# A change to a kernel

A Trainium2 kernel in raw Bass. Each change is traced through the code before it is run; then its result is given, and at the end why.

## The inputs

From the reference program:

~~~python
D_MODEL = 1024
BATCH = 1
SEQ = 512
DEPTH = 2
DEC_BATCH = 8
DEC_SEQ = 8
PAST_LEN = 4096
PAGE_SIZE = 128
N_META = 16
D_MIX = D_MODEL
D_A = D_MIX // 2
D_R = D_MIX - D_A
H_A = 4
DK = D_A // H_A
DV = D_A // H_A
CHUNK = 64
CONV_W = 4
NB_R = 8
BW_R = D_R // NB_R
C_RG = 8.0
D_FF = ((8 * D_MODEL // 3 + 127) // 128) * 128
D_IN = 4 * D_A + 2 * H_A + 2 * D_R
EPS = 1e-6
kernel_name = "hymba_deltanet_rglru_macaron_step"
_drawn_inputs = setup_inputs
def setup_inputs(seed: int = 0) -> dict:
    key = jax.random.key(seed)
    ks = iter(jax.random.split(key, 48))
    f32 = jnp.float32
    def nrm(shape, scale):
        return jax.random.normal(next(ks), shape, f32) * scale
    def gain(shape):
        return 1.0 + nrm(shape, 0.02)
    a_log = jnp.log(jax.random.uniform(next(ks), (DEPTH, H_A), f32, 1.0, 16.0))
    dtv = jnp.exp(jax.random.uniform(next(ks), (DEPTH, H_A), f32, math.log(1e-3), math.log(1e-1)))
    dt_bias = dtv + jnp.log(-jnp.expm1(-dtv))
    a_c = jax.random.uniform(next(ks), (DEPTH, D_R), f32, 0.9, 0.999)
    a_base = a_c ** (1.0 / C_RG)
    lru_lambda = jnp.log(a_base) - jnp.log1p(-a_base)
    return {
        'x_prompt': nrm((BATCH, SEQ, D_MODEL), 1.0),
        'x_sample': nrm((DEC_BATCH, DEC_SEQ, D_MODEL), 1.0),
        'state_delta': nrm((DEPTH, DEC_BATCH, H_A, DK, DV), 0.1),
        'state_delta_conv': nrm((DEPTH, DEC_BATCH, CONV_W - 1, 3 * D_A), 1.0),
        'state_lru': nrm((DEPTH, DEC_BATCH, D_R), 0.5),
        'state_lru_conv': nrm((DEPTH, DEC_BATCH, CONV_W - 1, D_R), 1.0),
        'meta_tokens': nrm((N_META, D_MODEL), 1.0),
        'norm_ffn1': gain((DEPTH, D_MODEL)),
        'w_ffn1_gate': nrm((DEPTH, D_MODEL, D_FF), D_MODEL ** -0.5),
        'w_ffn1_up': nrm((DEPTH, D_MODEL, D_FF), D_MODEL ** -0.5),
        'w_ffn1_down': nrm((DEPTH, D_FF, D_MODEL), D_FF ** -0.5),
        'norm_mix': gain((DEPTH, D_MODEL)),
        'w_in': nrm((DEPTH, D_MODEL, D_IN), D_MODEL ** -0.5),
        'conv_qkv': nrm((DEPTH, CONV_W, 3 * D_A), CONV_W ** -0.5),
        'a_log': a_log,
        'dt_bias': dt_bias,
        'norm_delta_out': gain((DEPTH, DV)),
        'conv_lru_w': nrm((DEPTH, CONV_W, D_R), CONV_W ** -0.5),
        'conv_lru_b': nrm((DEPTH, D_R), 0.01),
        'w_rgate': nrm((DEPTH, NB_R, BW_R, BW_R), BW_R ** -0.5),
        'b_rgate': nrm((DEPTH, D_R), 0.01),
        'w_igate': nrm((DEPTH, NB_R, BW_R, BW_R), BW_R ** -0.5),
        'b_igate': nrm((DEPTH, D_R), 0.01),
        'lru_lambda': lru_lambda,
        'w_out': nrm((DEPTH, D_MIX, D_MODEL), D_MIX ** -0.5),
        'norm_ffn2': gain((DEPTH, D_MODEL)),
        'w_ffn2_gate': nrm((DEPTH, D_MODEL, D_FF), D_MODEL ** -0.5),
        'w_ffn2_up': nrm((DEPTH, D_MODEL, D_FF), D_MODEL ** -0.5),
        'w_ffn2_down': nrm((DEPTH, D_FF, D_MODEL), D_FF ** -0.5),
        'norm_final': gain((D_MODEL,)),
    }
def setup_inputs(seed=0):
    import zlib
    import numpy as np
    out = dict(_drawn_inputs(seed))
    spreads = {}
    factors = {'norm_ffn1': 3.668,
     'norm_delta_out': 20.856,
     'b_rgate': 24.457,
     'b_igate': 8.0,
     'norm_ffn2': 5.239,
     'norm_final': 8.561}
    for name, (base, spread) in spreads.items():
        noise = np.random.default_rng([zlib.crc32(name.encode()), seed]).standard_normal(out[name].shape)
        drawn = base * np.exp(spread * noise) if base else spread * noise
        out[name] = __import__('jax').numpy.asarray(drawn.astype(out[name].dtype))
    for name, factor in factors.items():
        out[name] = (out[name] * factor).astype(out[name].dtype)
    return out
~~~

## The kernel

This version passes the check below. Parts that the changes do not touch are left out, as marked.

~~~python
from contextlib import ExitStack
import numpy as np
import concourse.bass as bass
from concourse import mybir
F32 = mybir.dt.float32
F32R = mybir.dt.float32r
ACT = mybir.ActivationFunctionType
ALU = mybir.AluOpType
P = 128
DEPTH, D, SEQ, N_META = 2, 1024, 512, 16
SEQS, SLEN = 8, 8
TP = N_META + SEQ
TS = SEQS * SLEN
# ... lines 14 to 18 left out
H, DK, DR = 4, 128, 512
# ... lines 20 to 25 left out
CH = [TS, P, P, P, P, TP - 4 * P]
T0 = [TP, 0, P, 2 * P, 3 * P, 4 * P]
NCH = len(CH)
LEVELS = [[2, 4]] + [[2, 4, 8, 16, 32, 64]] * 4 + [[2, 4, 8]]
# ... lines 30 to 34 left out
M_TRI, M_TRIS, M_GT, M_GTS, M_L1T, M_L2, M_L4, M_L8, M_L16, M_L32, M_L64, M_ID, M_ONE = range(13)
N_MASKS, IND = 13, slice(96, 104)
# ... lines 37 to 52 left out
def chunk_masks():
# ... lines 54 to 62 left out
    for s, at in LEVEL_MASK.items():
        m[at] = (row // (2 * s) == col // (2 * s)) & (row % (2 * s) >= s) & (col % (2 * s) < s)
    m[M_L1T] = (row // 2 == col // 2) & (col % 2 == 1) & (row % 2 == 0)
    m[M_ID] = row == col
# ... lines 67 to 69 left out
def build(nc, I, O):
# ... lines 71 to 75 left out
    with ctx:
# ... lines 77 to 79 left out
        with ExitStack() as st:
            y1, attn1, kdec1, vn1, r_s, v_new, o_s, qs = (
                sb(n, [P, H, P], F32, st) for n in ("y1", "attn1", "kdec1", "vn1", "r_s", "v_new", "o_s", "qs"))
            p_c, z_c = (sb(n, [P, H * P // 2], F32, st) for n in ("p_c", "z_c"))
# ... lines 84 to 96 left out
        mask = sb("mask", [P, N_MASKS, P])
# ... lines 98 to 117 left out
        with ExitStack() as st:
# ... lines 119 to 122 left out
            em, attn0, nt, z_m, y0 = (sb(n, [P, H, P], F32, st) for n in ("em", "attn0", "nt", "z_m", "y0"))
# ... lines 124 to 137 left out
        y_c, attn, kdec, vn_s = (y0, y1), (attn0, attn1), (kdec0, kdec1), (vn0, vn1)
        s0b = lt[:, :, :].rearrange("p a t -> p (a t)")[:, 0:2048].rearrange("p (h s d) -> p h s d", h=2, s=SEQS)
        vseg = cp[:, :, :].rearrange("p a t -> p (a t)")[:, 0:SEGS * P].rearrange("p (s d) -> p s d", s=SEGS)
        ks_t = acc[:, 0:4 * TS].rearrange("p (b k t) -> p b k t", b=2, k=2)
        pair = [ctx.enter_context(nc.psum_tensor(f"pair{n}", [P, 2, 512], F32)) for n in "ABCD"]
        PA0, PA1, PB0, PB1, PC0, PC1, PD0, PD1 = (pair[i // 2][:, i % 2, :] for i in range(8))
        w_loaded = [sem("w_loaded0"), sem("w_loaded1")]
        w_hi_done, w_lo_done, unit_done = (sem(n) for n in (
            "w_hi_done", "w_lo_done", "unit_done"))
        silu_done, prod_done, mid_hi_done, mid_done = (sem(n) for n in (
            "silu_done", "prod_done", "mid_hi_done", "mid_done"))
        h_hi_done, h_done, sq_hi_done, sq_done, ss_used = (sem(n) for n in (
            "h_hi_done", "h_done", "sq_hi_done", "sq_done", "ss_used"))
        rms_done, rstd_done, init_done = (sem(n) for n in (
            "rms_done", "rstd_done", "init_done"))
        x_loaded, gain_loaded, mask_loaded, small_loaded, s0a_loaded, s0b_loaded = (sem(n) for n in (
            "x_loaded", "gain_loaded", "mask_loaded", "small_loaded", "s0a_loaded", "s0b_loaded"))
        states_out, y_out, y_stored = (sem(n) for n in (
            "states_out", "y_out", "y_stored"))
        pad_done, conv_step, conv_done, kqv_done = (sem(n) for n in (
            "pad_done", "conv_step", "conv_done", "kqv_done"))
        wba_hi_done, wba_done, lg_done, lg_scaled, logit_done, kq_sq_done, kq_sum_done = (sem(n) for n in (
            "wba_hi_done", "wba_done", "lg_done", "lg_scaled", "logit_done", "kq_sq_done", "kq_sum_done"))
        tok_d, tok_a, gsum_done, gexp_done = (sem(n) for n in (
            "tok_d", "tok_a", "gsum_done", "gexp_done"))
        gelu_done, ri_done, lru_a, lru_d, silu_z_done = (sem(n) for n in (
            "gelu_done", "ri_done", "lru_a", "lru_d", "silu_z_done"))
        grhs_done, dt_done, em_done, emm_done, kq_done = (sem(n) for n in (
            "grhs_done", "dt_done", "em_done", "emm_done", "kq_done"))
        kt_done, vt_done, kdec_done, vscaled_done, nt_done, attn_done = (sem(n) for n in (
            "kt_done", "vt_done", "kdec_done", "vscaled_done", "nt_done", "attn_done"))
        y0_tmp, y0_done, z0_done, z_init, nz_done, p_done, zp_done, z_upd, zt_done, y_upd = (sem(n) for n in (
            "y0_tmp", "y0_done", "z0_done", "z_init", "nz_done", "p_done", "zp_done", "z_upd", "zt_done", "y_upd"))
        ks_done, qs_done, qs_scaled, r_done, zr_done, vnew_done, av_done, kv_done, s_done = (sem(n) for n in (
            "ks_done", "qs_done", "qs_scaled", "r_done", "zr_done", "vnew_done", "av_done", "kv_done", "s_done"))
        o_done, o_sq_done, o_step, o_rms_done, on_done, ot_done, og_done = (sem(n) for n in (
            "o_done", "o_sq_done", "o_step", "o_rms_done", "on_done", "ot_done", "og_done"))
        seg_done, kst_done, kstt_done, vseg_done, segkv_done, seg_s_done = (sem(n) for n in (
            "seg_done", "kst_done", "kstt_done", "vseg_done", "segkv_done", "seg_s_done"))
        oy_hi_done, oy_done = (sem(n) for n in (
            "oy_hi_done", "oy_done"))
        taken = [sem("taken" + n) for n in "ABCD"]
        block = ctx.enter_context(nc.Block())
# ... lines 181 to 186 stand in the diff
            return ap.unsqueeze(1).to_broadcast([ap.shape[0], n, ap.shape[1]])
        def cols(pr):
            return pair[pr][:, :, 0:HALF]
        def tiles(ap):
            return ap.rearrange("p (a t) -> p a t", a=2)
        def seq(ap, n=SEQS):
            return ap.rearrange("p (b t) -> p b t", b=n)
        def samples(buf, first, n):
            return seq(buf[:, SAMP0:PAD])[:, :, first:first + n]
        def xc(c):
            return s0a[:, :, :, :].rearrange("p h s d -> p (h s d)")[:, (c % 3) * T:(c % 3 + 1) * T]
        def head(t, n, m):
            return t[0:n, :, 0:m]
        def bank(b, n, m):
            return b[0:n, 0:H * m].rearrange("p (h m) -> p h m", h=H)
        def lower(ap, s):
            return ap.rearrange("p h (b t) -> p h b t", t=2 * s)[:, :, :, 0:s]
        def packed(b, n, s):
            return b[0:n, 0:H * n // 2].rearrange("p (h b t) -> p h b t", h=H, t=s)
        def tok_e(c, n, after):
            if c == 0:
                return e_gs[0:n, after * H:(after + 1) * H]
            if c == NCH - 1:
                return e_gt[0:n, after * H:(after + 1) * H]
            return e_g[0:n, after * 16 + (c - 1) * H:after * 16 + c * H]
        def seg_state(h, s):
            return (s0a if h < 2 else s0b)[:, h % 2, s, :]
        PARTS = ((P, slice(1, 5)), (CH[0], slice(0, 1)), (CH[5], slice(5, 6)))
        @block.sync
        def _(eng):
            for k in range(KT):
                eng.dma_start(x[:, k, :], I["xT"][k]).then_inc(x_loaded, 16)
            eng.sem_inc(w_lo_done, 2)
            def load(u, pairs, src, at, n):
                with eng.Fori(0, pairs) as it:
                    for s in range(2):
                        eng.wait_ge(w_lo_done, u + it * 2 + (s + 1))
                        eng.dma_start(w_raw[:, s, 0:n], src[at + it * 2 + s]).then_inc(w_loaded[s], 16)
            def ffn(l, f):
                u = l * U_LAYER + B_FFN[f]
                load(u, FA, I["wgu"], l * (4 * FT) + f * 2 * FT, KT * P)
                load(u + 2 * FA, KT // 2, I["wda"], l * (2 * KT) + f * KT, FA * P)
                load(u + (2 * FA + KT), FB, I["wgu"], l * (4 * FT) + (f * 2 * FT + 2 * FA), KT * P)
                load(u + (2 * FT + KT), KT // 2, I["wdb"], l * (2 * KT) + f * KT, FB * P)
            with eng.Fori(0, DEPTH) as l:
                ffn(l, 0)
                load(l * U_LAYER + B_MIX, U_MIX // 2, I["win"], l * U_MIX, KT * P)
                load(l * U_LAYER + B_OUT, U_OUT // 2, I["wout"], l * U_OUT, KT * P)
                ffn(l, 1)
            for k in range(KT):
                eng.wait_ge(y_out, k + 1)
                eng.dma_start(O["y"][k], x[:, k, :]).then_inc(y_stored, 16)
            eng.wait_ge(y_stored, 16 * KT)
            eng.wait_ge(states_out, DEPTH * 16 * 5)
        @block.gpsimd
        def _(eng):
            count = eng.alloc_register("awaited_count")
            def apart(sem, value):
                eng.reg_mov(count, value)
                eng.wait_ge(mask_loaded, 16)
                eng.wait_ge(sem, count)
            eng.dma_start(gain0[:, :], I["gain0"]).then_inc(gain_loaded, 16)
            eng.dma_start(mask[:, :, :], I["mask"]).then_inc(mask_loaded, 16)
            with eng.Fori(0, DEPTH) as l:
                eng.wait_ge(rstd_done, l * NORMS + 1)
                for dst, name in ((vec[:, :], "vec"), (w_ba[:, :], "wba"), (w_ri[:, :, :, :], "wri"),
                                  (conv_hist[:, :, :, :], "chist"), (lru_h0[:, :, :], "lru0")):
                    eng.dma_start(dst, I[name][l]).then_inc(small_loaded, 16)
                u = l * U_LAYER + B_MIX
                with eng.Fori(0, U_MIX // 2) as it:
                    for s in range(2):
# ... lines 258 to 264 stand in the diff
                def spread(c):
                    n = CH[c]
                    if c:
                        eng.wait_ge(dt_done, l * NCH + c)
                    tri = bh(mask[0:n, M_TRIS if c == 0 else M_TRI, 0:n], H)
                    eng.tensor_tensor(head(gr_hi, n, n), tri, bc(g_hi[0:n, c, :].bitcast(F32), n), ALU.mult)
                    eng.tensor_tensor(head(gr_lo, n, n), tri, bc(g_lo[0:n, c, :], n), ALU.mult).then_inc(grhs_done, 1)
                spread(0)
                apart(lru_d, l * (4 * LRU_D) + 4 * LRU_D + 1)
                eng.dma_start(s0a[:, :, :, :], I["s0"][l * 2]).then_inc(s0a_loaded, 16)
                eng.dma_start(s0b, I["s0"][l * 2 + 1]).then_inc(s0b_loaded, 16)
                eng.dma_start(O["conv"][l], conv_new[:, :, :]).then_inc(states_out, 16)
                eng.dma_start(O["lru"][l], lru_new[:, :, :]).then_inc(states_out, 16)
                spread(1)
                spread(2)
                apart(seg_s_done, l * H + H)
                eng.dma_start(O["ds"][l * 2], s0a[:, :, :, :]).then_inc(states_out, 16)
                eng.dma_start(O["ds"][l * 2 + 1], s0b).then_inc(states_out, 16)
                for c in range(3, NCH):
                    spread(c)
                apart(s_done, l * NCH + NCH)
                eng.dma_start(O["dp"][l], s_p[:, :, :]).then_inc(states_out, 16)
        @block.scalar
        def _(eng):
            eng.sem_inc(unit_done, 2)
            eng.sem_inc(ss_used, 2)
            eng.sem_inc(kqv_done, 1)
            def split(u, s, n):
                eng.wait_ge(w_loaded[s], u * 8 + (16 - 8 * s))
                eng.wait_ge(unit_done, u + 1)
                eng.activation(w_hi[:, s, 0:n], w_raw[:, s, 0:n], ACT.Copy).then_inc(w_hi_done, 1)
            def new_x(m, s, gain, nsq):
                eng.wait_ge(ss_used, nsq + 1)
                eng.activation(sq[:, s, :], x[:, m, :], ACT.Square)
                eng.activation(sq_hi[:, s, :], x[:, m, :], ACT.Square).then_inc(sq_hi_done, 1)
                eng.activation(h_hi[:, m, :], x[:, m, :], ACT.Copy, scale=gain).then_inc(h_hi_done, 1)
            def root(norm):
                eng.wait_ge(ss_used, norm * KT + (KT + 2))
                eng.activation(tiles(rms[:, :]), cols(3), ACT.Sqrt, bias=eps[:, 0:1], scale=1.0 / D).then_inc(rms_done, 1)
            def gate_up(u, ab, tg, n, prev):
                def gate(use, s):
                    eng.wait_ge(taken[s], use + 2)
                    eng.activation(silu_s[:, s, :], gate_s[:, s, :], ACT.Silu).then_inc(silu_done, 1)
                def up(t, k, s):
                    eng.wait_ge(prod_done, t + 1)
                    eng.activation(mid_hi[:, k, :], prod[:, s, :], ACT.Copy).then_inc(mid_hi_done, 1)
# ... lines 311 to 345 left out
            def mix(l, prev):
# ... lines 347 to 359 left out
                def w_ba_high():
                    eng.activation(w_ba_hi[:, :], w_ba[:, :], ACT.Copy).then_inc(wba_hi_done, 1)
# ... lines 362 to 371 left out
                def tok2():
                    eng.wait_ge(gsum_done, l + 1)
                    eng.activation(e_g[:, :], PD0[:, 0:32], ACT.Exp)
                    eng.activation(e_gs[0:CH[0], :], PD0[0:CH[0], 32:40], ACT.Exp)
                    eng.activation(e_gt[0:CH[5], :], PD0[0:CH[5], 40:48], ACT.Exp)
                    eng.activation(e_last[:, :], PD0[:, 48:48 + SUM_G], ACT.Exp).then_inc(gexp_done, 1)
# ... lines 378 to 408 left out
                    elif n < 22:
                        if n % 2:
                            evac_gate((n - 14) // 2)
                    else:
                        evac_z(n - 22)
                    if n == 14:
                        squares()
                    if n == 15:
                        tok1()
                    if n == 17:
                        tok2()
                    if n >= 18:
                        (lru_2 if n % 2 else lru_1)((n - 18) // 2)
                for c in range(NCH + 1):
                    if c < NCH:
                        decays(l, c)
                    if c:
                        scale_qs(l, c - 1)
                    if c < NCH:
                        first_z(l, c)
                        new_y(l, c, 0)
                    if c:
                        o_squares(l, c - 1)
                    if c < NCH:
                        new_y(l, c, 1)
                    if c:
                        o_root(l, c - 1)
                    if c < NCH:
                        for k in range(2, len(LEVELS[c])):
                            new_y(l, c, k)
                eng.wait_ge(og_done, l * NCH + NCH)
                for j in range(KT):
                    eng.activation(mid_hi[:, j, :], kqv[:, 8 + j, :] if j < 4 else y_s[:, j - 4, :], ACT.Copy).then_inc(oy_hi_done, 1)
            def decays(l, c):
                n = CH[c]
                eng.wait_ge(dt_done, l * NCH + c + 1)
                eng.activation(head(em, n, n), bank(PD0, n, n), ACT.Exp).then_inc(em_done, 1)
            def first_z(l, c):
                n = CH[c]
                eng.wait_ge(z0_done, l * NCH + c + 1)
                eng.activation(packed(z_c, n, LEVELS[c][0]), lower(bank(PC0, n, n), LEVELS[c][0]), ACT.Copy)
# ... lines 450 to 457 stand in the diff
                    for h in range(H):
                        eng.wait_ge(seg_done, l * H + (h + 1))
                        if h >= 2:
                            eng.wait_ge(kstt_done, l * H + (h - 1))
                        eng.activation(ks_t[:, h % 2, :, :], (PB0, PB1)[h % 2][:, 0:2 * n].rearrange("p (k t) -> p k t", k=2), ACT.Copy).then_inc(kst_done, 1)
                    eng.wait_ge(kstt_done, l * H + H)
                else:
                    eng.wait_ge(qs_done, l * (NCH - 1) + c)
                for h in range(H):
                    ins = eng.activation(qs[0:n, h, :], PA1[0:n, h * P:(h + 1) * P], ACT.Copy, scale=tok_e(c, n, 0)[:, h:h + 1])
                ins.then_inc(qs_scaled, 1)
            def o_squares(l, c):
                n = CH[c]
                eng.wait_ge(o_done, l * NCH + c + 1)
                for h in range(H):
                    ins = eng.activation(qs[0:n, h, :], o_s[0:n, h, :], ACT.Square, accum_out=o_ss[0:n, h:h + 1])
                ins.then_inc(o_sq_done, 1)
            def o_root(l, c):
                n = CH[c]
                eng.wait_ge(o_step, l * (3 * NCH) + (3 * c + 1))
                eng.activation(o_rms[0:n, :], o_ms[0:n, :], ACT.Sqrt, bias=eps[0:n, 0:1]).then_inc(o_rms_done, 1)
            eng.wait_ge(gain_loaded, 16)
            eng.wait_ge(x_loaded, 16 * KT)
            eng.wait_ge(init_done, 1)
            for k in range(KT):
                new_x(k, k % 2, gain0[:, k:k + 1], k)
            root(0)
            with eng.Fori(0, DEPTH) as l:
                t = ffn(l, 0, lambda s: None)
                mix(l, t)
                t = to_x(l * U_LAYER + B_OUT, l * AB_LAYER + AB_OUT, KT * P, l * NORMS + 2, V_N2, lambda s: None)
                t(0)
                t(1)
                root(l * NORMS + 2)
                eng.wait_ge(states_out, l * (16 * 5) + 16 * 5)
                t = ffn(l, 1, lambda s: None)
                t(0)
                t(1)
                root(l * NORMS + 3)
        @block.vector
        def _(eng):
            def split(u, s, n):
                eng.wait_ge(w_hi_done, u + 1)
                eng.tensor_tensor(w_lo[:, s, 0:n], w_raw[:, s, 0:n], w_hi[:, s, 0:n].bitcast(F32), ALU.subtract).then_inc(w_lo_done, 1)
            def h_low(m, gain, nh):
                eng.wait_ge(h_hi_done, nh + 1)
                eng.scalar_tensor_tensor(h_lo[:, m, :], x[:, m, :], gain, h_hi[:, m, :].bitcast(F32), ALU.mult, ALU.subtract).then_inc(h_done, 1)
            def new_x(m, s, gain, nsq):
                eng.wait_ge(sq_hi_done, nsq + 1)
                eng.tensor_tensor(sq_lo[:, s, :], sq[:, s, :], sq_hi[:, s, :].bitcast(F32), ALU.subtract).then_inc(sq_done, 1)
# ... lines 508 to 512 left out
            def gate_up(u, ab, cd, tg, n, prev):
# ... lines 514 to 516 left out
                def up(v, use, t, k, s):
# ... lines 518 to 523 left out
                    eng.tensor_tensor(mid_lo[:, k, :], prod[:, s, :], mid_hi[:, k, :].bitcast(F32), ALU.subtract).then_inc(mid_done, 1)
# ... lines 525 to 562 left out
            def mix(l, prev):
# ... lines 564 to 603 left out
                def tok1a():
                    lp = PC0[:, 0:NCH * 8].rearrange("p (c j) -> p c j", c=NCH)
# ... lines 606 to 614 left out
                def tok1b():
# ... lines 616 to 633 left out
                    eng.tensor_tensor(g_lo[:, :, :], g[:, :, :], g_hi[:, :, :].bitcast(F32), ALU.subtract)
                    step(eng.tensor_tensor(g_seg[0:TS, :, :], bc(mask[0:TS, M_GTS, IND], H), bh(g[0:TS, 0, :], SEGS), ALU.mult))
                    assert count[0] == T_G
                def tok2():
                    kp = PC1[:, 0:NCH * 8].rearrange("p (c j) -> p c j", c=NCH)
                    eng.wait_ge(kq_sum_done, l + 1)
# ... lines 640 to 680 left out
                eng.tensor_tensor(w_ba_lo[:, :], w_ba[:, :], w_ba_hi[:, :].bitcast(F32), ALU.subtract).then_inc(wba_done, 1)
# ... lines 682 to 686 left out
                for m in range(12, U_MIX):
# ... lines 688 to 696 left out
                    else:
                        if m == 20:
                            eng.wait_ge(kq_sum_done, l + 1)
# ... lines 700 to 724 left out
                    level(l, c, 1)
                    if old:
                        o_mean(l, c - 1)
                    level(l, c, 2)
                    if old:
                        o_norm(l, c - 1)
                    level(l, c, 3)
                    if old:
                        o_gate(l, c - 1)
                    level(l, c, 4)
                    level(l, c, 5)
                for j in range(KT):
                    eng.wait_ge(oy_hi_done, l * KT + (j + 1))
                    eng.tensor_tensor(mid_lo[:, j, :], kqv[:, 8 + j, :] if j < 4 else y_s[:, j - 4, :],
                                      mid_hi[:, j, :].bitcast(F32), ALU.subtract).then_inc(oy_done, 1)
            def tk(name, c):
                return tok[name][0:CH[c], c, :]
            def decays(l, c):
                n, lc = CH[c], l * NCH + c
                tri = bh(mask[0:n, M_TRIS if c == 0 else M_TRI, 0:n], H)
                eng.wait_ge(em_done, lc + 1)
                eng.tensor_tensor(head(em, n, n), head(em, n, n), tri, ALU.mult).then_inc(emm_done, 1)
            def start(l, c):
                n, lc, y = CH[c], l * NCH + c, y_c[c % 2]
                eng.wait_ge(emm_done, lc + 1)
                eng.wait_ge(kq_done, lc + 1)
                for h in range(H):
                    ins = eng.scalar_tensor_tensor(nt[0:n, h, 0:n], PC0[0:n, h * n:(h + 1) * n], tok["bk2"][0:n, c, h:h + 1],
                                                   em[0:n, h, 0:n], ALU.mult, ALU.mult)
                ins.then_inc(nt_done, 1)
                eng.wait_ge(nt_done, lc + 1)
                eng.tensor_tensor(head(y, n, n), head(nt, n, n), bh(mask[0:n, M_L1T, 0:n], H), ALU.mult).then_inc(y0_tmp, 1)
                eng.wait_ge(y0_tmp, lc + 1)
                eng.tensor_tensor(head(y, n, n), bh(mask[0:n, M_ID, 0:n], H), head(y, n, n), ALU.subtract).then_inc(y0_done, 1)
                eng.tensor_tensor(head(attn[c % 2], n, n), bank(PC1, n, n), head(em, n, n), ALU.mult).then_inc(attn_done, 1)
                eng.wait_ge(kt_done, lc + 1)
                eng.tensor_tensor(kdec[c % 2][0:n, :, :], bank(PD1, n, P), bc(tok_e(c, n, 1), P), ALU.mult).then_inc(kdec_done, 1)
            def scale_v(l, c):
                n, lc = CH[c], l * NCH + c
                eng.wait_ge(vt_done, lc + 1)
                eng.tensor_tensor(vn_s[c % 2][0:n, :, :], bank(PD0, n, P), bc(tk("nk", c), P), ALU.mult).then_inc(vscaled_done, 1)
# ... lines 766 to 783 stand in the diff
                    eng.wait_ge(kstt_done, l * H + H)
                else:
                    eng.wait_ge(ks_done, l * (NCH - 1) + c)
                eng.wait_ge(vscaled_done, lc + 1)
                for h in range(H):
                    ins = eng.scalar_tensor_tensor(r_s[0:n, h, :], PA0[0:n, h * P:(h + 1) * P], tok_e(c, n, 0)[:, h:h + 1],
                                                   vn_s[c % 2][0:n, h, :], ALU.mult, ALU.subtract)
                ins.then_inc(r_done, 1)
            def new_v(l, c):
                n, lc = CH[c], l * NCH + c
                eng.wait_ge(zr_done, lc + 1)
                eng.tensor_tensor(v_new[0:n, :, :], bank(PB0, n, P), bc(tk("nb", c), P), ALU.mult).then_inc(vnew_done, 1)
            def update(l, c):
                n, lc = CH[c], l * NCH + c
                if c:
                    eng.wait_ge(kv_done, l * (NCH - 1) + c)
                    for h in range(H):
                        at = (c - 1) * H + h
                        ins = eng.scalar_tensor_tensor(s_p[:, h, :], s_p[:, h, :], e_last[:, at:at + 1],
                                                       PB1[:, h * P:(h + 1) * P], ALU.mult, ALU.add)
                    ins.then_inc(s_done, 1)
                    eng.wait_ge(s_done, l * NCH + (c + 1))
                eng.wait_ge(av_done, lc + 1)
                eng.wait_ge(qs_scaled, lc + 1)
                eng.tensor_tensor(o_s[0:n, :, :], qs[0:n, :, :], bank(PA0, n, P), ALU.add).then_inc(o_done, 1)
                if c == 0:
                    eng.wait_ge(vnew_done, lc + 1)
                    segments(l, 0)
            def o_mean(l, c):
                n = CH[c]
                eng.wait_ge(o_sq_done, l * NCH + c + 1)
                eng.scalar_tensor_tensor(o_ms[0:n, :], o_ss[0:n, :], 1.0 / DK, tk("rq2", c), ALU.mult, ALU.mult).then_inc(o_step, 1)
                if c == 0:
                    segments(l, 1)
            def o_norm(l, c):
                n, lc, st = CH[c], l * NCH + c, l * (3 * NCH) + 3 * c
                eng.wait_ge(o_rms_done, lc + 1)
                eng.reciprocal(o_rec[0:n, :], o_rms[0:n, :]).then_inc(o_step, 1)
                eng.wait_ge(o_step, st + 2)
                eng.tensor_tensor(o_fac[0:n, :], o_rec[0:n, :], tk("rq", c), ALU.mult).then_inc(o_step, 1)
                eng.wait_ge(o_step, st + 3)
                eng.tensor_tensor(o_s[0:n, :, :], o_s[0:n, :, :], bc(o_fac[0:n, :], P), ALU.mult).then_inc(on_done, 1)
                if c == 0:
                    segments(l, 2)
            def o_gate(l, c):
                n, t0 = CH[c], T0[c]
                eng.wait_ge(ot_done, l * NCH + c + 1)
                eng.scalar_tensor_tensor(kqv[:, 8:12, t0:t0 + n], bank(PA1, P, n), vec[:, V_ON:V_ON + 1],
# ... lines 832 to 834 left out
            def segments(l, h):
                n, i = CH[0], l * H + (h + 1)
                eng.tensor_tensor(vseg[0:n, :, :], bh(v_new[0:n, h, :], SEGS), bc(mask[0:n, M_GTS, IND], P), ALU.mult).then_inc(vseg_done, 1)
                eng.wait_ge(segkv_done, i)
                for s in range(SEGS):
                    at = (NCH - 1) * H + s * H + h
                    ins = eng.scalar_tensor_tensor(seg_state(h, s), seg_state(h, s), e_last[:, at:at + 1],
# ... lines 842 to 851 left out
            eng.tensor_copy(ones_r[:, :], mask[:, M_ONE, :]).then_inc(init_done, 1)
# ... lines 853 to 872 left out
        def _(eng):
            def product(pr, s, nk, hi, lo, u, each=None):
                eng.wait_ge(w_lo_done, u + 3)
                for k in range(nk):
                    if each:
                        each(k)
                    w = slice(k * P, (k + 1) * P)
# ... lines 880 to 922 left out
            def mix(l, last_squares):
# ... lines 924 to 942 left out
                def turn_logits():
                    eng.wait_ge(lg_scaled, l + 1)
                    for c in range(NCH):
                        n, t0 = CH[c], T0[c]
                        ins = eng.matmul(PC0[0:n, c * 8:c * 8 + 8], z_s[0:8, 0, t0:t0 + n], mask[0:8, M_ID, 0:8], start=True, stop=True)
                    ins.then_inc(logit_done, 1)
                def kq_sums():
                    for j in range(8):
                        eng.wait_ge(kq_sq_done, l * 8 + (j + 1))
                        for c in range(NCH):
                            n, t0 = CH[c], T0[c]
                            ins = eng.matmul(PC1[0:n, c * 8 + j:c * 8 + j + 1], (sq_k if j < 4 else sq_q)[:, j % 4, t0:t0 + n],
                                             mask[:, M_ONE, 0:1], start=True, stop=True)
                    ins.then_inc(kq_sum_done, 1)
                def g_sums():
                    g, ns, nr = tok["g"], CH[0], CH[5]
                    eng.wait_ge(tok_d, l * TOK_D + T_G)
                    g4 = g[:, 1:5, :].rearrange("p c h -> p (c h)")
                    mm = lambda out, a, b: eng.matmul(out, a, b, start=True, stop=True)
                    mm(PD0[:, 0:16], mask[:, M_TRI, :], g4)
                    mm(PD0[:, 16:32], mask[:, M_GT, :], g4)
                    mm(PD0[0:ns, 32:36], mask[0:ns, M_TRIS, 0:ns], g[0:ns, 0, :])
                    mm(PD0[0:ns, 36:40], mask[0:ns, M_GTS, 0:ns], g[0:ns, 0, :])
                    mm(PD0[0:nr, 40:44], mask[0:nr, M_TRI, 0:nr], g[0:nr, 5, :])
                    mm(PD0[0:nr, 44:48], mask[0:nr, M_GT, 0:nr], g[0:nr, 5, :])
                    mm(PD0[:, 48:64], mask[:, M_ONE, :], g4)
                    mm(PD0[:, 64:68], mask[0:nr, M_ONE, :], g[0:nr, 5, :])
                    mm(PD0[:, 68:68 + SEGS * H], mask[0:ns, M_ONE, :], g_seg[0:ns, :, :].rearrange("p s h -> p (s h)")).then_inc(gsum_done, 1)
# ... lines 971 to 988 left out
                        kq_sums()
                        g_sums()
                    if n >= 16 and n % 2 == 0:
                        ri((n - 16) // 2)
                for c in range(NCH + 1):
                    new, old = c < NCH, c > 0
                    if new:
                        start(l, c)
                    if old:
                        old_state(l, c - 1)
                    if new:
                        first_z(l, c)
                    if old:
                        z_r(l, c - 1)
                    level(l, c, 0)
                    if old:
                        update(l, c - 1)
                    level(l, c, 1)
                    if c == 1:
                        segments(l, 1)
                    level(l, c, 2)
                    if c == 1:
                        segments(l, 2)
                    level(l, c, 3)
                    if old:
                        o_turned(l, c - 1)
                    level(l, c, 4)
                    level(l, c, 5)
                    if new:
                        turn_z(l, c, len(LEVELS[c]) - 1)
            count = eng.alloc_register("awaited_count")
            def wait(c, sem, value):
                if CH[c] < P:
                    eng.reg_mov(count, value)
                    eng.wait_ge(init_done, 2)
                    value = count
                eng.wait_ge(sem, value)
            def mm(out, a, b):
                return eng.matmul(out, a, b, start=True, stop=True)
            def start(l, c):
                n, lc, t0 = CH[c], l * NCH + c, T0[c]
                tt = slice(t0, t0 + n)
# ... lines 1031 to 1037 stand in the diff
                    ins = mm(PC1[0:n, h * n:(h + 1) * n], kqv[:, 4 + h, tt], kqv[:, 8 + h, tt])
                ins.then_inc(kq_done, 1)
                wait(c, grhs_done, lc + 1)
                for part in (gr_hi, gr_lo):
                    ins = eng.matmul(bank(PD0, n, n), after_r[0:n, c == 0, 0:n], head(part, n, n), start=part is gr_hi, stop=part is gr_lo)
                ins.then_inc(dt_done, 1)
                for h in range(H):
                    ins = eng.transpose(PD1[0:n, h * P:(h + 1) * P], kqv[:, 4 + h, tt], mask[:, M_ID, :])
                ins.then_inc(kt_done, 1)
            def first_z(l, c):
                n, lc, t0 = CH[c], l * NCH + c, T0[c]
                wait(c, em_done, lc + 1)
                for h in range(H):
                    ins = eng.transpose(PD0[0:n, h * P:(h + 1) * P], kqv[:, h, t0:t0 + n], mask[:, M_ID, :])
                ins.then_inc(vt_done, 1)
                wait(c, y0_done, lc + 1)
                for h in range(H):
                    ins = eng.transpose(PC0[0:n, h * n:(h + 1) * n], y_c[c % 2][0:n, h, 0:n], mask[0:n, M_ID, 0:n])
                ins.then_inc(z0_done, 1)
# ... lines 1057 to 1063 stand in the diff
                else:
# ... lines 1065 to 1089 stand in the diff
                    wait(c, s_done, l * NCH + c)
                    wait(c, og_done, l * NCH + c)
                    for h in range(H):
                        ins = mm(PA0[0:n, h * P:(h + 1) * P], kqv[:, 4 + h, t0:t0 + n], s_p[:, h, :])
                    ins.then_inc(ks_done, 1)
                    for h in range(H):
                        ins = mm(PA1[0:n, h * P:(h + 1) * P], kqv[:, 8 + h, t0:t0 + n], s_p[:, h, :])
                    ins.then_inc(qs_done, 1)
                    return
                wait(c, s0a_loaded, l * 16 + 16)
                wait(c, s0b_loaded, l * 16 + 16)
                def turn_head(h):
                    wait(c, kst_done, l * H + (h + 1))
                    eng.transpose(PA0[0:n, h * P:(h + 1) * P], ks_t[:, h % 2, 0, :], mask[:, M_ID, :])
                    eng.transpose(PA1[0:n, h * P:(h + 1) * P], ks_t[:, h % 2, 1, :], mask[:, M_ID, :]).then_inc(kstt_done, 1)
                for h in range(H):
                    out = (PB0, PB1)[h % 2][:, 0:2 * n].rearrange("p (k t) -> p k t", k=2)
                    for s in range(SEGS):
                        a, b = s * SLEN, (s + 1) * SLEN
                        ins = mm(out[:, :, a:b], seg_state(h, s), kqv[:, 4 + h:9 + h:4, t0 + a:t0 + b])
                    ins.then_inc(seg_done, 1)
                    if h:
                        turn_head(h - 1)
                turn_head(3)
# ... lines 1114 to 1120 stand in the diff
            def update(l, c):
                n = CH[c]
                wait(c, vnew_done, l * NCH + c + 1)
                if c:
                    for h in range(H):
                        ins = mm(PB1[:, h * P:(h + 1) * P], kdec[c % 2][0:n, h, :], v_new[0:n, h, :])
                    ins.then_inc(kv_done, 1)
                for h in range(H):
                    ins = mm(PA0[0:n, h * P:(h + 1) * P], attn[c % 2][0:n, h, 0:n], v_new[0:n, h, :])
                ins.then_inc(av_done, 1)
                if c == 0:
                    segments(l, 0)
            def segments(l, h):
                i, n = l * H + (h + 1), CH[0]
                wait(0, vseg_done, i)
                if h:
                    wait(0, seg_s_done, i - 1)
                mm(PB0[:, :], kdec[0][0:n, h, :], vseg[0:n, 0:4, :])
                mm(PB1[:, :], kdec[0][0:n, h, :], vseg[0:n, 4:8, :]).then_inc(segkv_done, 1)
            def o_turned(l, c):
                n = CH[c]
                wait(c, on_done, l * NCH + c + 1)
                for h in range(H):
                    ins = eng.transpose(PA1[:, h * n:(h + 1) * n], o_s[0:n, h, :], mask[0:n, M_ID, 0:n])
                ins.then_inc(ot_done, 1)
                if c == 0:
                    segments(l, 3)
            eng.wait_ge(init_done, 2)
            for k in range(KT):
                squares(k % 2, k, k == 0, k == KT - 1)
            with eng.Fori(0, DEPTH) as l:
                t = ffn(l, 0, l * NORMS)
                mix(l, t)
                t = to_x(l * U_LAYER + B_OUT, l * AB_LAYER + AB_OUT, KT, l * NORMS + 2,
                         lambda k: eng.wait_ge(oy_done, l * KT + (k + 1)))
                t()
                t = ffn(l, 1, l * NORMS + 2)
                t()
_OUTS = {"y": (KT, P, T), "conv": (DEPTH, P, 16, 27), "lru": (DEPTH, P, 4, 9), "dp": (DEPTH, P, H, P), "ds": (DEPTH * 2, P, 2, SEQS, P)}
def _units(w, m_tiles):
    rows = w.shape[0]
    return w.reshape(rows // P, P, m_tiles, P).transpose(2, 1, 0, 3).reshape(m_tiles, P, rows)
# ... lines 1163 to 1166 left out
def _layout(a):
# ... lines 1168 to 1171 left out
    for l in range(DEPTH):
# ... lines 1173 to 1175 left out
        after = n1[l + 1] if l + 1 < DEPTH else a["norm_final"]
# ... lines 1177 to 1185 left out
        for g, name in enumerate(("w_rgate", "w_igate")):
            for b in range(8):
                r = slice((b % 2) * 64, (b % 2 + 1) * 64)
# ... lines 1189 to 1203 left out
    return {"xT": x.T.reshape(KT, P, T), "gain0": _per_tile(n1[0]), "mask": chunk_masks(), "vec": np.stack(vec),
# ... lines 1205 to 1223 left out
    I = {n[3:]: nc.dram_tensor(n, v.shape, mybir.dt.from_np(v.dtype), kind="ExternalInput").ap() for n, v in arrays.items()}
# ... lines 1225 to 1228 left out
~~~

## The check

Each version is built for the chip and then run in the instruction-level simulator with its race detector on. The run must end, and the outputs must be finite and agree with the reference within bounds. A version can fail by a data race, a semaphore race, a deadlock, NaN or inf, wrong values, a read of memory that it has not written, or a refusal by the build. The simulator fills memory that was never written with NaN and refuses most reads of bytes that still belong to an earlier tile.

## Change 1, to the kernel above

~~~diff
--- before.py
+++ after.py
@@ -181,6 +181,8 @@
         def lv(c, k):
             return sum(len(LEVELS[i]) for i in range(c)) + k
         LV = lv(NCH, 0)
+        def at(l, c, k, g):
+            return l * (2 * LV) + (2 * lv(c, k) + g + 1)
         def bc(ap, n):
             return ap.unsqueeze(2).to_broadcast([ap.shape[0], ap.shape[1], n])
         def bh(ap, n):
@@ -258,7 +260,7 @@
                         eng.wait_ge(w_hi_done, u + it * 2 + (s + 1))
                         eng.tensor_tensor(w_lo[:, s, 0:KT * P], w_raw[:, s, 0:KT * P],
                                           w_hi[:, s, 0:KT * P].bitcast(F32), ALU.subtract).then_inc(w_lo_done, 1)
-                eng.wait_ge(kq_sum_done, l + 1)
+                apart(kq_sum_done, l + 1)
                 eng.tensor_copy(after_r[:, 0, :], mask[:, M_GT, :])
                 eng.tensor_copy(after_r[:, 1, :], mask[:, M_GTS, :])
                 eng.wait_ge(tok_d, l * TOK_D + T_G)
@@ -450,8 +452,10 @@
                 eng.activation(head(z_m, n, n), bank(PC0, n, n), ACT.Copy).then_inc(z_init, 1)
             def new_y(l, c, k):
                 n = CH[c]
-                eng.wait_ge(zt_done, l * LV + (lv(c, k) + 1))
-                eng.activation(head(y_c[c % 2], n, n), bank(PD0, n, n), ACT.Copy).then_inc(y_upd, 1)
+                for g in range(2):
+                    hs = slice(2 * g, 2 * g + 2)
+                    eng.wait_ge(zt_done, at(l, c, k, g))
+                    eng.activation(y_c[c % 2][0:n, hs, 0:n], bank(PD0, n, n)[:, hs], ACT.Copy).then_inc(y_upd, 1)
             def scale_qs(l, c):
                 n = CH[c]
                 if c == 0:
@@ -766,18 +770,22 @@
             def level(l, c, k):
                 if c == NCH or k >= len(LEVELS[c]):
                     return
-                n, s, i = CH[c], LEVELS[c][k], l * LV + (lv(c, k) + 1)
-                eng.wait_ge(nz_done, i)
+                n, s = CH[c], LEVELS[c][k]
                 m = mask[0:n, LEVEL_MASK[s], 0:n].rearrange("p (b t) -> p b t", t=2 * s)[:, :, 0:s]
-                eng.tensor_tensor(packed(p_c, n, s), packed(PC0, n, s),
-                                  m.unsqueeze(1).to_broadcast([n, H, n // (2 * s), s]), ALU.mult).then_inc(p_done, 1)
-                if k == 0:
-                    eng.wait_ge(z_init, l * NCH + c + 1)
-                else:
-                    eng.wait_ge(z_upd, i - 1)
-                eng.wait_ge(zp_done, i)
-                z = lower(head(z_m, n, n), s)
-                eng.tensor_tensor(z, z, packed(PC1, n, s), ALU.subtract).then_inc(z_upd, 1)
+                for g in range(2):
+                    hs = slice(2 * g, 2 * g + 2)
+                    eng.wait_ge(nz_done, at(l, c, k, g))
+                    eng.tensor_tensor(packed(p_c, n, s)[:, hs], packed(PC0, n, s)[:, hs],
+                                      m.unsqueeze(1).to_broadcast([n, 2, n // (2 * s), s]), ALU.mult).then_inc(p_done, 1)
+                for g in range(2):
+                    hs = slice(2 * g, 2 * g + 2)
+                    if k == 0:
+                        eng.wait_ge(z_init, l * NCH + c + 1)
+                    else:
+                        eng.wait_ge(z_upd, at(l, c, k - 1, g))
+                    eng.wait_ge(zp_done, at(l, c, k, g))
+                    z = lower(head(z_m, n, n), s)[:, hs]
+                    eng.tensor_tensor(z, z, packed(PC1, n, s)[:, hs], ALU.subtract).then_inc(z_upd, 1)
             def residual(l, c):
                 n, lc = CH[c], l * NCH + c
                 if c == 0:
@@ -1031,7 +1039,7 @@
                 if c == 0:
                     wait(c, lru_a, l * (4 * LRU_A) + (3 * LRU_A + 2))
                 else:
-                    wait(c, y_upd, l * LV + lv(c, 0))
+                    wait(c, y_upd, l * (2 * LV) + 2 * lv(c, 0))
                 for h in range(H):
                     mm(PC0[0:n, h * n:(h + 1) * n], kqv[:, 4 + h, tt], kqv[:, 4 + h, tt])
                 for h in range(H):
@@ -1057,7 +1065,7 @@
             def level(l, c, k):
                 if c == NCH or k >= len(LEVELS[c]):
                     return
-                n, s, i = CH[c], LEVELS[c][k], l * LV + (lv(c, k) + 1)
+                n, s = CH[c], LEVELS[c][k]
                 if k:
                     turn_z(l, c, k - 1)
                     z = lower(head(z_m, n, n), s)
@@ -1065,25 +1073,28 @@
                     wait(c, z_init, l * NCH + c + 1)
                     wait(c, attn_done, l * NCH + c + 1)
                     z = packed(z_c, n, s)
-                for h in range(H):
-                    ins = mm(packed(PC0, n, s)[:, h], nt[0:n, h, 0:n], z[:, h])
-                ins.then_inc(nz_done, 1)
-                wait(c, p_done, i)
-                if k:
-                    wait(c, y_upd, i - 1)
-                for h in range(H):
-                    ins = mm(packed(PC1, n, s)[:, h], y_c[c % 2][0:n, h, 0:n], packed(p_c, n, s)[:, h])
-                ins.then_inc(zp_done, 1)
+                for g in range(2):
+                    for h in (2 * g, 2 * g + 1):
+                        ins = mm(packed(PC0, n, s)[:, h], nt[0:n, h, 0:n], z[:, h])
+                    ins.then_inc(nz_done, 1)
+                for g in range(2):
+                    wait(c, p_done, at(l, c, k, g))
+                    if k:
+                        wait(c, y_upd, at(l, c, k - 1, g))
+                    for h in (2 * g, 2 * g + 1):
+                        ins = mm(packed(PC1, n, s)[:, h], y_c[c % 2][0:n, h, 0:n], packed(p_c, n, s)[:, h])
+                    ins.then_inc(zp_done, 1)
             def turn_z(l, c, k):
-                n, i = CH[c], l * LV + (lv(c, k) + 1)
-                wait(c, z_upd, i)
-                if k:
-                    wait(c, y_upd, i - 1)
-                else:
-                    wait(c, vscaled_done, l * NCH + c + 1)
-                for h in range(H):
-                    ins = eng.transpose(PD0[0:n, h * n:(h + 1) * n], z_m[0:n, h, 0:n], mask[0:n, M_ID, 0:n])
-                ins.then_inc(zt_done, 1)
+                n = CH[c]
+                for g in range(2):
+                    wait(c, z_upd, at(l, c, k, g))
+                    if k:
+                        wait(c, y_upd, at(l, c, k - 1, g))
+                    else:
+                        wait(c, vscaled_done, l * NCH + c + 1)
+                    for h in (2 * g, 2 * g + 1):
+                        ins = eng.transpose(PD0[0:n, h * n:(h + 1) * n], z_m[0:n, h, 0:n], mask[0:n, M_ID, 0:n])
+                    ins.then_inc(zt_done, 1)
             def old_state(l, c):
                 n, t0 = CH[c], T0[c]
                 if c:
@@ -1114,7 +1125,7 @@
             def z_r(l, c):
                 n = CH[c]
                 wait(c, r_done, l * NCH + c + 1)
-                wait(c, y_upd, l * LV + lv(c + 1, 0))
+                wait(c, y_upd, l * (2 * LV) + 2 * lv(c + 1, 0))
                 for h in range(H):
                     ins = mm(PB0[0:n, h * P:(h + 1) * P], y_c[c % 2][0:n, h, 0:n], r_s[0:n, h, :])
                 ins.then_inc(zr_done, 1)
~~~

### Trace

1. Hunks in order.
 - Helper `at(l, c, k, g)`: a new count, `l * (2 * LV) + (2 * lv(c, k) + g + 1)`.
 - GpSimd: `eng.wait_ge(kq_sum_done, l + 1)` becomes `apart(kq_sum_done, l + 1)`, ahead of the writes to `after_r`.
 - Scalar `new_y`: two half copies (heads 0-1, then 2-3) from PD0 into `y_c`; waits on `zt_done`, increments `y_upd` twice.
 - Vector `level`: two masked products PC0 -> `p_c`, then two subtractions of PC1 from `z_m`; semaphores `nz_done`, `p_done`, `zp_done`, `z_upd`.
 - Tensor `start`: the `y_upd` count is doubled.
 - Tensor `level`: matmuls into PC0 and PC1 in two groups, each group with its own increment.
 - Tensor `turn_z`: transposes into PD0 in two groups.
 - Tensor `z_r`: the `y_upd` count is doubled.

2. Counts. The lengths of `LEVELS` are 2, 6, 6, 6, 6, 3, so LV = 29 and a layer now gives 58 increments on each of the six semaphores.
 - First trip (l=0, c=0, k=0): values 1 and 2.
 - Middle (l=0, c=3, k=2): lv = 2+6+6+2 = 16, so 33 and 34.
 - Last (l=1, c=5, k=2): lv = 28, so 58+56+1 = 115 and 116. 116 equals two layers of 58.

 `start` for c=1 waits for `2 * lv(1, 0)` = 4 on `y_upd`, and chunk 0 gives 2 levels x 2 halves = 4. `z_r` for c=0 waits for the same 4. The counts close.

3. Is the name `at` shadowed? `update` and `segments` on Vector assign a local `at` inside their own functions, and `load` has a parameter `at`. Neither function contains the changed calls, so in the printed lines `level`, `new_y` and `turn_z` see the helper.

4. GpSimd `apart`: it moves the value to `count`, waits `mask_loaded` at 16, then waits the semaphore. The mask DMA is issued earlier on this queue with nothing in front that needs `kq_sum_done`, so the added wait is met. It only strengthens the ordering for `mask[:, M_GT, :]`. Harmless.

5. Can the new waits form a cycle? Take chunk 1, k=0. Tensor issues nz g0, nz g1, then waits `p_done` g0. Vector waits `nz_done` g0, makes p g0, waits `nz_done` g1, makes p g1, then waits `zp_done` g0. Tensor gives zp g0 and zp g1. Vector gives z g0 and z g1. `turn_z` then waits `z_upd` for each half, and Scalar copies each half. Every wait points to an earlier action; no cycle.

6. Data reuse of `p_c`, `y_c`, `z_m`.
 - `p_c` half g at level k+1 is rewritten after `nz_done` of k+1, whose matmuls follow the zp matmuls of level k; matmuls complete in program order.
 - `y_c` half g is rewritten after `zt_done` of that half; the zp matmuls that read it are earlier on Tensor.
 - `z_m` half g is changed after `zp_done` of that half, after every nz matmul reading `z_m`. The transposes wait `z_upd` of their half.

 Byte-wise these are ordered.

7. Shapes. For n=128, s=2, `packed(PC0, n, s)[:, hs]` is [128, 2, 32, 2], `m` broadcasts to [n, 2, 32, 2], and `lower(...)[:, hs]` has the same shape. For n=64 the blocks are 16; for n=16, s=8 there is one. One PSUM input per Vector instruction, fp32; legal.

8. Does `start=True` in the second group disturb the first? It clears written-bits over the bank, not data, and no group accumulates onto the other. Closed for values.

9. Now the banks. `PC0` is `pair[2][:, 0, :]`, 512 fp32 = 2 KiB, one bank. `packed(PC0, 128, s)` uses columns 0-255: g0 is 0-127 and g1 is 128-255, same bank and same partitions. Tensor runs:

 `for g in range(2): for h in (2 * g, 2 * g + 1): ins = mm(packed(PC0, n, s)[:, h], ...)`, then `ins.then_inc(nz_done, 1)`.

 There is no wait between g0's increment and g1's matmuls. Vector needs only `eng.wait_ge(nz_done, at(l, c, k, g))`, value 1 for c=0, k=0, g=0, to start reading PC0. At that moment matmuls for heads 2 and 3 write PC0. What orders Vector's read of g0 against Tensor's write of g1? Tensor's next wait is `wait(c, p_done, ...)`, after both groups. Nothing orders them. The Trainium skill's PSUM page states that a TensorE write and a VectorE access to one bank and quadrant collide even at disjoint columns, and that the hardware does not arbitrate. The old code gave one `nz_done` after all four heads, so this overlap is new.

10. The same question for PC1. Tensor gives `zp_done` g0, then needs only `p_done` g1 (and `y_upd` g1) before writing heads 2-3 of PC1. Vector's subtraction of g0 needs only `zp_done` g0 and reads PC1. Vector had given `p_done` g1 before it, so Tensor's g1 writes and that read are unordered. A second conflict.

11. PD0. `turn_z` gives `zt_done` g0 and next waits `z_upd` g1 and, for k=0, `vscaled_done`. Neither depends on Scalar's g0 copy. Scalar's `new_y` g0 then reads PD0 while the g1 transposes write it. For k>0 the `y_upd` wait names level k-1, so it does not order this copy either. A third one.

12. Did the earlier form keep banks apart elsewhere? `start` puts the decay matmuls in PD0 and then transposes into PD1 while Scalar reads PD0; the segment products alternate PB0 and PB1. Those printed overlaps use different banks, so they do not show that same-bank overlap is tolerated.

13. Weighing. Counts, waits, shapes and byte-level reuse hold. The bank overlap is met first at chunk 0, level 0 of layer 0: Vector reads PC0 heads 0-1 with Tensor writing PC0 heads 2-3, unordered on every schedule. The disjoint columns keep the values right if banks are ignored, which is the remaining route to a pass. The forecast is a race report on a PSUM bank, PC0 first, then PC1 and PD0.

Verdict before the run: it fails with a data race (chance of passing: 20 in 100).

### Result

The version failed with a data race.

~~~text
PsumBankConflict: PSUM bank conflict (core 0): DVE READ(pairC) and the earlier PE WRITE(pairC) both use PSUM bank 4, partitions 0-31, and nothing orders them: the earlier instruction is PE instruction #4537 and engine DVE is only synchronized with PE instructions through #4535.
Prior Instruction I-7769 :  PE Matmult out=[dt.float32@pairC_set+96:[[1024, 64], [1, 32]]] in=[dt.float32@z_c_set+96:[[256, 64], [1, 32]], dt.float32@nt_set+384:[[512, 64], [1, 64]]] start_tensor_calc=True stop_tensor_calc=True tile_size=(64, 64) tile_position=(0, 0)  update:S[nz_done]++1
Current Instruction I-3620 : DVE TensorTensor wait:S[nz_done]>=R[DVE_tmp_3617] out=[dt.float32@p_c_set:[[256, 64], [1, 64]]] in=[dt.float32@pairC_set:[[1024, 64], [1, 64]], dt.float32@mask_set+640:[[1664, 64], [0, 2], [4, 16], [1, 2]]] op=AluOpType.mult  update:S[p_done]++1
~~~

## Trying a fix

Step 9 found it: bank 4 is PC0; `pairC_set+96` is head 3 at n=64, PE #4537, while DVE's `nz_done` wait covers only through #4535. Steps 10 and 11 name the siblings. Each half needs its own bank: PC0/PC1 serve both products, PD0/PD1 the transposes.

~~~diff
--- before.py
+++ after.py
@@ -456,5 +456,5 @@
                     hs = slice(2 * g, 2 * g + 2)
                     eng.wait_ge(zt_done, at(l, c, k, g))
-                    eng.activation(y_c[c % 2][0:n, hs, 0:n], bank(PD0, n, n)[:, hs], ACT.Copy).then_inc(y_upd, 1)
+                    eng.activation(y_c[c % 2][0:n, hs, 0:n], bank((PD0, PD1)[g], n, n)[:, hs], ACT.Copy).then_inc(y_upd, 1)
             def scale_qs(l, c):
                 n = CH[c]
@@ -776,5 +776,5 @@
                     hs = slice(2 * g, 2 * g + 2)
                     eng.wait_ge(nz_done, at(l, c, k, g))
-                    eng.tensor_tensor(packed(p_c, n, s)[:, hs], packed(PC0, n, s)[:, hs],
+                    eng.tensor_tensor(packed(p_c, n, s)[:, hs], packed((PC0, PC1)[g], n, s)[:, hs],
                                       m.unsqueeze(1).to_broadcast([n, 2, n // (2 * s), s]), ALU.mult).then_inc(p_done, 1)
                 for g in range(2):
@@ -786,5 +786,5 @@
                     eng.wait_ge(zp_done, at(l, c, k, g))
                     z = lower(head(z_m, n, n), s)[:, hs]
-                    eng.tensor_tensor(z, z, packed(PC1, n, s)[:, hs], ALU.subtract).then_inc(z_upd, 1)
+                    eng.tensor_tensor(z, z, packed((PC0, PC1)[g], n, s)[:, hs], ALU.subtract).then_inc(z_upd, 1)
             def residual(l, c):
                 n, lc = CH[c], l * NCH + c
@@ -1076,5 +1076,5 @@
                 for g in range(2):
                     for h in (2 * g, 2 * g + 1):
-                        ins = mm(packed(PC0, n, s)[:, h], nt[0:n, h, 0:n], z[:, h])
+                        ins = mm(packed((PC0, PC1)[g], n, s)[:, h], nt[0:n, h, 0:n], z[:, h])
                     ins.then_inc(nz_done, 1)
                 for g in range(2):
@@ -1083,5 +1083,5 @@
                         wait(c, y_upd, at(l, c, k - 1, g))
                     for h in (2 * g, 2 * g + 1):
-                        ins = mm(packed(PC1, n, s)[:, h], y_c[c % 2][0:n, h, 0:n], packed(p_c, n, s)[:, h])
+                        ins = mm(packed((PC0, PC1)[g], n, s)[:, h], y_c[c % 2][0:n, h, 0:n], packed(p_c, n, s)[:, h])
                     ins.then_inc(zp_done, 1)
             def turn_z(l, c, k):
@@ -1094,5 +1094,5 @@
                         wait(c, vscaled_done, l * NCH + c + 1)
                     for h in (2 * g, 2 * g + 1):
-                        ins = eng.transpose(PD0[0:n, h * n:(h + 1) * n], z_m[0:n, h, 0:n], mask[0:n, M_ID, 0:n])
+                        ins = eng.transpose((PD0, PD1)[g][0:n, h * n:(h + 1) * n], z_m[0:n, h, 0:n], mask[0:n, M_ID, 0:n])
                     ins.then_inc(zt_done, 1)
             def old_state(l, c):
~~~

Each half's second product overwrites its bank only after that half's `p_done`; the next level's first product follows `z_upd`. The new risk is earlier readers: `attn_done` covers PC1 at level 0, and `z_upd` g1 follows the `kdec` read of PD1 on Vector. The next `start` waits for every `y_upd`. Counts are untouched. A hidden fault in the left-out Vector loop or in byte reuse remains possible, but the printed orderings favour a pass. Chance of passing: 88 in 100.

The patched version passed the check.

The pass confirms the split under this check, though the patched version was not run on a chip. It cures the fault: halves use separate banks, the counts are unchanged, and no printed overlap is given up. The sibling hunks were not tested alone. "The next `start` waits for every `y_upd`" fails for chunk 0, which waits for `lru_a`; before chunk 0 of layer 1, layer 0's `z_r` of chunk 5 has already waited for them. Separate banks are one remedy; a wait for the reader would also give order.

## Why change 1 failed

The rule that decides the case comes from the Trainium skill's PSUM page, and the run applies it: PSUM must be guarded by bank × quadrant, disjoint columns included. Before the change, one `nz_done`, `zp_done` or `zt_done` followed all four heads, so a reader never started while its bank was still being written for that step.

A run on a chip can go wrong too: where the accesses overlap in time, that page gives `PSUM_COLLISION` and mostly wrong read data.

The trace in hindsight. The forecast was right, and step 9 decided it. The counts in step 2 recompute: 2+6+6+6+6+3 = 29, so 58 a layer; 33 and 34; 115 and 116. The result settles the doubt left in steps 12 and 13: the check refuses unordered same-bank accesses of two engines at disjoint columns. Steps 10 and 11 name the PC1 and PD0 conflicts; no message reports them, and neither was run separately. The patched version has neither, since the halves use separate banks. Step 3 rested partly on left-out lines for other uses of `at`, as its words "in the printed lines" admit.

To carry over. When one completion increment over a PSUM bank is split into several so that a reader can start early, check that the producer's next writes go to another bank or another 32-partition quadrant, or wait for that reader; disjoint columns of one bank and quadrant do not separate TensorE from VectorE or ScalarE.
